# A change to a kernel

A Trainium2 kernel in raw Bass. Each change is traced through the code before it is run; then its result is given, and at the end why.

## The inputs

From the reference program:

~~~python
D_MODEL = 1024
BATCH = 1
SEQ = 256
DEPTH = 1
ATT_HEADS = 8
ATT_KV_HEADS = 2
ATT_HEAD_DIM = 64
ATT_GROUP = ATT_HEADS // ATT_KV_HEADS
WINDOW = 128
ATT_BLOCK = 128
RET_HEADS = 4
RET_KEY_DIM = 128
RET_VAL_DIM = 256
RET_CHUNK = 128
D_FF = -(-8 * D_MODEL // (3 * 256)) * 256
EPS = 1e-6
ATT_Q_W = ATT_HEADS * ATT_HEAD_DIM
ATT_KV_W = ATT_KV_HEADS * ATT_HEAD_DIM
RET_QK_W = RET_HEADS * RET_KEY_DIM
RET_V_W = RET_HEADS * RET_VAL_DIM
IN_WIDTHS = (ATT_Q_W, ATT_KV_W, ATT_KV_W, RET_QK_W, RET_QK_W, RET_V_W, RET_V_W, D_MODEL, D_MODEL)
D_IN = sum(IN_WIDTHS)
CHUNK = 64
MIX_A_WIDTH = D_MODEL // 2
MIX_B_WIDTH = D_MODEL - MIX_A_WIDTH
A_GROUPS = 8
A_GROUP_DIM = MIX_A_WIDTH // A_GROUPS
A_BLOCK = 128
B_HEADS = 8
B_HEAD_DIM = MIX_B_WIDTH // B_HEADS
B_LEFT_CHUNKS = 8
B_BAND = (B_LEFT_CHUNKS + 1) * CHUNK
REL_CLIP = 128
PEER_HEADS = 8
PEER_NKEYS = 128
PEER_EXPERTS = PEER_NKEYS * PEER_NKEYS
PEER_QDIM = 256
PEER_HALF = PEER_QDIM // 2
PEER_TOPK = 16
def setup_inputs(seed=0):
    out = dict(first_inputs(seed))
    for name, value in second_inputs(seed + 1).items():
        if name != "x":
            out[name + "_2"] = value
    return out
def setup_inputs(seed=0):
    import zlib
    import numpy as np
    out = dict(_drawn_inputs(seed))
    spreads = {}
    factors = {'norm_mix': 3.041,
     'att_sinks': 9.862,
     'ret_gn_gain': 6.869,
     'norm_ffn': 3.694,
     'ln_mix_g_2': 3.991,
     'gmlp_norm_g_2': 20.04,
     'q_norm_g_2': 8.0,
     'k_norm_g_2': 8.0,
     'rel_bias_2': 22.477,
     'ln_ffn_g_2': 64.0,
     'gmlp_b_s_2': 3.485}
    for name, (base, spread) in spreads.items():
        noise = np.random.default_rng([zlib.crc32(name.encode()), seed]).standard_normal(out[name].shape)
        drawn = base * np.exp(spread * noise) if base else spread * noise
        out[name] = __import__('jax').numpy.asarray(drawn.astype(out[name].dtype))
    for name, factor in factors.items():
        out[name] = (out[name] * factor).astype(out[name].dtype)
    return out
~~~

## The kernel

This version passes the check below. Parts that the changes do not touch are left out, as marked.

~~~python
import math
from contextlib import ExitStack
import concourse.bass as bass
# ... lines 4 to 10 stand in the diff
    ALU, ACT, AX = mybir.AluOpType, mybir.ActivationFunctionType, mybir.AxisListType
    ds = bass.ds
    P = 128
    S, D = x.shape[1], x.shape[2]
    TB = S // P
    KD = D // P
    EPS = 1e-6
    MASKED = -1e30
    HEADS, KV_HEADS, HD = 8, 2, 64
    GROUP = HEADS // KV_HEADS
    RH, RK, RV = 4, 128, 256
    FF = w_gate.shape[2]
    IN2 = w_in_2.shape[2]
    HALF = D // 2
# ... lines 25 to 27 left out
    CHUNK = 512
    AQ, AK, AV, RQ, RKO, RVO = 0, 512, 640, 768, 1280, 1792
# ... lines 30 to 33 left out
    RET_SCALE = RK ** -0.5
    HD_SCALE = HD ** -0.5
    C_IN, C_ATT, C_RET, C_OUT, C_FF, C_DOWN, C_IN2, C_OUT2, C_QUERY, C_END = 0, 12, 14, 16, 18, 29, 40, 45, 47, 51
    N_FF = FF // 256
    assert N_FF == C_DOWN - C_FF == C_IN2 - C_DOWN
    def numbered(*groups):
        at, first = 0, {}
# ... lines 41 to 44 left out
    TR = numbered(("q_att", 2), ("k_att", 1), ("ret_qk", 4), ("p_att", 6),
# ... lines 46 to 56 left out
    NORM = numbered(("norm2", 1), ("norm3", 1), ("norm4", 1))
# ... lines 58 to 65 left out
    PROBS_AT = {(b, h0 + h): 4 * n + h * (b + 1) for n, (b, h0, hn) in enumerate(SCORE_JOBS) for h in range(hn)}
    G_RET, G_BS, G_Q, G_K, G_MIX, G_COLS = 0, 8, 16, 17, 18, 32
    SC_MIX, SC_AQ, SC_FFN, SC_FINAL, SC_IN2, SC_PEER, SC_COLS = 0, 2, 4, 6, 8, 10, 12
    SCALES = numbered(("norm1", 1), ("norm2", 2), ("final", 1), ("norm4", 2))
    RING = 8
# ... lines 71 to 74 left out
    with ctx:
        def sb(name, shape, dt=f32):
            return ctx.enter_context(nc.sbuf_tensor(name, shape, dt))
        def sem(name):
            return ctx.enter_context(nc.semaphore(name))
        RAW, BIG, ARENA = 4 * 2048, TB * IN1 + 512, 12288
        AT_RAW = 0
        AT_BIG = AT_RAW + RAW
        AT_ARENA = AT_BIG + BIG
# ... lines 84 to 88 left out
        ctx.enter_context(nc.sbuf_tensor("slab", [P, SLAB], f32))
        def at(name, offset, shape, dt=f32):
            return nc.alloc_sbuf_tensor_at(name, shape, dt, offset=slab_at + 4 * offset)
        x_sb = sb("x_sb", [P, TB, D])
# ... lines 93 to 97 left out
        w_split = [w_both[:, i] for i in range(2)]
        last_raw = at("last_raw", AT_W, [P, 2, 4, 1024])
        raw = at("raw", AT_RAW, [P, 2, 2, 2048])
        query_hi_at = at("query_hi", AT_RAW + 4096, [P, 4, 2, CHUNK], f32r)
        late_raw = at("late_raw", AT_LATE, [P, 4, 2, CHUNK])
        uv_at = [AT_BIG + 2 * D * i for i in range(4)] + [AT_ARENA + 8192, AT_SPARE, AT_BIG + 10240, AT_ARENA + 2048]
        uv_ring = [at(f"uv_ring{i}", uv_at[i], [P, 2 * D]) for i in range(RING)]
# ... lines 105 to 111 stand in the diff
        gate_row = at("gate_row", AT_BIG + 11264, [P, HALF])
        junk = at("junk", AT_ARENA, [P, 8, CHUNK])
        probs_of = [at("probs0", AT_ARENA, [P, HEADS, P])[:], at("probs1", AT_ARENA + 1024, [P, HEADS, 2 * P])[:]]
# ... lines 115 to 121 left out
        ffT = [at("ffT_hi", AT_ARENA, [P, 22, S], f32r), at("ffT_lo", AT_ARENA + 22 * S, [P, 22, S], f32r)]
# ... lines 123 to 136 left out
        ident = sb("ident", [P, P])
        scales = sb("scales", [P, SC_COLS])
        xT = xn[:].rearrange("p a b -> p (a b)").rearrange("p (k t) -> p k t", k=KD)
        neg_dist = at("neg_dist", AT_LATE + 3072, [P, 2 * P])
# ... lines 141 to 146 stand in the diff
        sinks = sb("sinks", [P, HEADS])
        iota16 = sb("iota16", [P, TOPK])
# ... lines 149 to 151 left out
        ss = sb("ss", [P, 32])
# ... lines 153 to 162 left out
        T = AT_BIG + 8192
# ... lines 164 to 184 left out
        hid = [sb(f"hid{i}", [P, TOPK]) for i in range(2)]
        hid_g = [sb(f"hid_g{i}", [P, TOPK]) for i in range(2)]
        wgt = [sb(f"wgt{i}", [P, TOPK]) for i in range(2)]
        gemm = [ctx.enter_context(nc.psum_tensor(f"gemm{i}", [P, CHUNK], f32)) for i in range(4)]
        trb = [ctx.enter_context(nc.psum_tensor(f"trb{i}", [P, CHUNK], f32)) for i in range(2)]
        mmb = [ctx.enter_context(nc.psum_tensor(f"mmb{i}", [P, CHUNK], f32)) for i in range(2)]
# ... lines 191 to 196 stand in the diff
        w_landed = [[sem(f"w_landed{p}{h}") for h in range(2)] for p in range(2)]
        hi_ready, lo_ready = sem("hi_ready"), sem("lo_ready")
# ... lines 199 to 201 left out
        w_used = sem("w_used")
        g_filled = [sem("g_filled0"), sem("g_filled1")]
        g_free = [sem(f"g_free{i}") for i in range(4)]
        tr_hi = sem("tr_hi")
        tr_filled = sem("tr_filled")
# ... lines 207 to 211 left out
        normed = sem("normed")
# ... lines 213 to 238 left out
            def link(self, ins):
                self.put(ins)
                self.settle()
# ... lines 242 to 247 left out
        def landed(c):
            ffn_so_far = len([k for k in range(C_FF, C_DOWN) if k % 2 == c % 2 and k <= c])
            return 16 * (c // 2 + 1) + 16 * ffn_so_far
# ... lines 251 to 360 left out
        def _(pool):
# ... lines 362 to 375 left out
            pool.wait_ge(w_landed[0][1], 16)
            pool.dma_start(rel_ext[:, 127:127 + REL], rel_bias_2[0]).then_inc(rel_loaded, 16)
# ... lines 378 to 383 left out
            pool.wait_ge(rel_stored, 16)
            pool.wait_ge(tr_filled, TR["merged"] + 4)
# ... lines 386 to 392 stand in the diff
            pool.wait_ge(qk_normed, TB)
            pool.dma_start(keys_t[:], peer_keys_t).then_inc(keys_landed, 16)
            LAST = TB * PEER_HEADS - 1
            def gather(k, par, width=2 * D):
# ... lines 397 to 401 left out
            for k in range(TOPK):
                pool.wait_ge(row_free, k + 1)
                if k == 0:
                    pool.wait_ge(g_filled[1], RIGHT_FILLED)
                if k == 2:
                    pool.wait_ge(g_filled[1], LEFT_FILLED)
                if k == 6:
                    pool.wait_ge(g_filled[1], FILLED_FIRST)
# ... lines 410 to 422 left out
            for k in range(TOPK):
                pool.wait_ge(row_free, LAST * TOPK + k + 1)
                gather(k, 1, 2 * D if k < APART else D)
            for k in range(APART, TOPK):
                nc.gpsimd.indirect_dma_start(
                    out=uv_ring[k % RING][:, D:2 * D], out_offset=None, in_=peer_uv,
                    element_offset=D, in_offset=bass.IndirectOffsetOnAxis(ap=expert[1][:, k:k + 1], axis=0),
                ).then_inc(v_landed[k - APART], 16)
# ... lines 431 to 437 stand in the diff
                    if prev is not None:
                        if q < 3:
                            act.wait_ge(w_used, prev * 3 + (q + 1))
                        else:
# ... lines 442 to 448 stand in the diff
                cols = slice(half * CHUNK, (half + 1) * CHUNK)
                nc.scalar.activation(junk[:, 4 + 2 * b + half if spill is None else spill, :], x_sb[:, b, cols], ACT.Square, scale=D ** -0.5,
# ... lines 451 to 463 left out
            def tile_out(c, par, b, dst, func=ACT.Copy, scale=1.0, width=CHUNK):
                act.wait_ge(g_filled[b], c + 1)
                nc.scalar.activation(dst, gemm[2 * par + b][:, 0:width], func, scale=scale).then_inc(g_free[2 * par + b], 1)
            def pairs_out(c, par, dst, scale):
                for b in range(TB):
                    act.wait_ge(g_filled[b], c + 1)
# ... lines 470 to 603 left out
            def ff_hi(f, par):
                p = (TR["ff"] + par) % 2
                act.wait_ge(tr_filled, f + (TR["ff"] + 1))
                nc.scalar.activation(ffT[0][:, ds(f * 2, 2), :].rearrange("p k t -> p (k t)"), trb[p][:], ACT.Copy).then_inc(tr_hi, 1)
# ... lines 608 to 621 left out
            hi_at(C_DOWN + 1, n=512)
            ff_hi(10, 0)
            nc.scalar.preload_act_table(ACT.Sqrt)
            for n in range(2, 4):
                hi_at(C_DOWN + n, n=512)
# ... lines 627 to 633 stand in the diff
                                     scale=D ** -0.5, accum_out=ss[:, at + 2 * b + half:at + 2 * b + half + 1]).then_inc(squared, 1)
# ... lines 635 to 653 stand in the diff
            def in2_pairs_out(n):
                pairs_out(C_IN2 + n, n % 2, lambda b: proj2[:, b, IN2_COLS[n]:IN2_COLS[n] + CHUNK], scale_of(SC_IN2))
            def key_columns(b):
                tr_out_copy(TR["qk_band"] + 2 * b + 1, kT2[:, :, b * P:(b + 1) * P], scale=gains[:, G_K:G_K + 1])
            def qk_squares(n):
# ... lines 659 to 685 stand in the diff
                    tr_out_copy(P_BAND[n], probs_t[:, 4 * n:4 * n + 4, :])
            def gmlp_u(b):
                tile_out(C_IN2 + 4, 0, b, proj2[:, b, 0:HALF], ACT.Gelu_apprx_tanh, scale=scales[:, SC_IN2 + b:SC_IN2 + b + 1])
            def out2_hi(quarters):
                for q in quarters:
                    act.wait_ge(w_landed[1][q // 2], landed(C_OUT2))
                    nc.scalar.activation(out2_split[0][q][:], raw[:, 1, q // 2, (q % 2) * 1024:(q % 2 + 1) * 1024], ACT.Copy).then_inc(out2_hi_ready, 1)
            def out2_main_hi(q):
                hi(C_OUT2 - 1, 0, landed(C_OUT2 + 1), quarters=(q,))
            def first_hi(quarters):
                for q in quarters:
                    act.wait_ge(w_landed[1][q // 2], landed(C_QUERY))
                    nc.scalar.activation(first_split[0][q][:], query_raw(0, q, FIRST_COLS), ACT.Copy).then_inc(first_hi_ready, 1)
            def query_hi(n, quarters):
                for q in quarters:
                    if n < 2:
                        act.wait_ge(w_landed[(C_QUERY + n) % 2][q // 2], landed(C_QUERY + n))
                    else:
                        act.wait_ge((third_landed if n == 2 else fourth_landed)[q], 16)
                    if n == 1:
                        act.wait_ge(lo_ready, 4 * M_SECOND + q + 1)
                    elif q < 3:
                        act.wait_ge(w_used, 3 * (M_SECOND + n - 1) + q + 1)
                    else:
                        act.wait_ge(g_filled[1], FILLED_SECOND + n - 1 if n else RIGHT_FILLED)
# ... lines 711 to 834 left out
            weigh(TB * PEER_HEADS - 1, 1, 1, exp_next=False)
        @block.vector
# ... lines 837 to 847 stand in the diff
                for n in jobs:
                    half, b = job_of(name, n)
                    t = TR[name] + n
                    dve.wait_ge(tr_hi, SPLIT[name] + n + 1)
                    if gain is None:
                        V.tensor_tensor(hT[1][:, 4 * half:4 * half + 4, b * P:(b + 1) * P], trb[t % 2][:].rearrange("p (k t) -> p k t", k=4),
                                        hT[0][:, 4 * half:4 * half + 4, b * P:(b + 1) * P].bitcast(f32), ALU.subtract).then_inc(tr_out[t % 2], 1)
                    else:
                        for k in range(4):
                            g = gain + 4 * half + k
                            ins = V.scalar_tensor_tensor(out=hT[1][:, 4 * half + k, b * P:(b + 1) * P], in0=trb[t % 2][:, k * P:(k + 1) * P],
                                                         scalar=gains[:, g:g + 1], in1=hT[0][:, 4 * half + k, b * P:(b + 1) * P].bitcast(f32),
                                                         op0=ALU.mult, op1=ALU.subtract)
                        ins.then_inc(tr_out[t % 2], 1)
            def one_lo_columns(name, half, b):
                t = TR[name]
                dve.wait_ge(tr_hi, SPLIT[name] + 1)
                cols = slice(b * P, (b + 1) * P)
                V.tensor_tensor(hT[1][:, 4 * half:4 * half + 4, cols], trb[t % 2][:].rearrange("p (k t) -> p k t", k=4),
                                hT[0][:, 4 * half:4 * half + 4, cols].bitcast(f32), ALU.subtract).then_inc(tr_out[t % 2], 1)
            def copy_out_tr(n, dst, src):
                dve.wait_ge(tr_filled, n + 1)
                V.tensor_copy(dst, src).then_inc(tr_out[n % 2], 1)
            def inverse_root(at, width, job, dst=None, done=None):
# ... lines 872 to 880 left out
                ins = V.tensor_tensor(r if dst is None else dst, r, t, ALU.mult)
# ... lines 882 to 891 left out
            def gained(b, half, row):
                cols = slice(half * CHUNK, (half + 1) * CHUNK)
                V.tensor_tensor(xn[:, b, cols], x_sb[:, b, cols], row[:, cols], ALU.mult).then_inc(normed, 1)
# ... lines 895 to 1088 left out
            def ff_lo(f, par):
                p = (TR["ff"] + par) % 2
                dve.wait_ge(tr_hi, f + (SPLIT["ff"] + 1))
                V.tensor_tensor(ffT[1][:, ds(f * 2, 2), :].rearrange("p k t -> p (k t)"), trb[p][:],
                                ffT[0][:, ds(f * 2, 2), :].rearrange("p k t -> p (k t)").bitcast(f32), ALU.subtract).then_inc(tr_out[p], 1)
# ... lines 1094 to 1103 left out
            lo_at(C_DOWN, n=512)
            ff_up(C_FF + 10, 0)
            ff_lo(9, 1)
            lo_at(C_DOWN + 1, n=512)
            ff_lo(10, 0)
# ... lines 1109 to 1146 stand in the diff
            me.link(V.tensor_tensor(s2, s2, first, ALU.mult))
# ... lines 1148 to 1160 stand in the diff
            for b in range(TB):
                qk = proj2[:, b, D:2 * D].rearrange("p (n h d) -> p n h d", n=2, d=HD)
                each = rstd[:, 0:32].rearrange("p (n b h) -> p n b h", n=2, b=TB)[:, :, b, :]
                V.tensor_tensor(qk, qk, each.unsqueeze(3).to_broadcast([P, 2, HEADS, HD]), ALU.mult).then_inc(qk_normed, 1)
            def query_band(b):
                t = TR["qk_band"] + 2 * b
                dve.wait_ge(tr_filled, t + 1)
                V.tensor_scalar(qT[:, :, b * P:(b + 1) * P], trb[t % 2][:].rearrange("p (i t) -> p i t", i=PAIRS),
                                gains[:, G_Q:G_Q + 1], HD_SCALE, ALU.mult, ALU.mult).then_inc(tr_out[t % 2], 1)
            def band_scores(jobs):
                for n in jobs:
# ... lines 1172 to 1174 left out
                    for h in range(hn):
                        ins = V.tensor_tensor_reduce(out=probs_of[b][:, h0 + h, :], in0=mmb[m % 2][:, h * w:(h + 1) * w],
                                                     in1=rel_toep[:, h0 + h, w - 1::-1] if w < 256 else rel_toep[:, h0 + h, ::-1], scale=1.0, scalar=-3.0e38,
                                                     op0=ALU.add, op1=ALU.max, accum_out=mx[:, b, h0 + h:h0 + h + 1])
                        if h < hn - 1:
                            me.put(ins)
                        else:
                            ins.then_inc(mm_out[m % 2], 1)
            def band_max(b, jobs_out):
# ... lines 1184 to 1210 stand in the diff
                me.link(V.reciprocal(den[:, b, :], den[:, b, :]))
                dve.wait_ge(mm_filled, m + 1)
                V.tensor_tensor(proj2[:, b, D:D + HALF].rearrange("p (h d) -> p h d", h=HEADS), mmb[m % 2][:].rearrange("p (h d) -> p h d", h=HEADS),
                                den[:, b, :].unsqueeze(2).to_broadcast([P, HEADS, HD]), ALU.mult).then_inc(mm_out[m % 2], 1)
            def gate_out(n):
                m = MM["gate"] + n
                dve.wait_ge(mm_filled, MM["gate"] + 2)
                for b in range(TB):
                    ins = V.tensor_tensor(proj2[:, b, HALF + 4 * n * HD:HALF + 4 * (n + 1) * HD].rearrange("p (g c) -> p g c", g=4),
# ... lines 1220 to 1223 left out
                    else:
                        ins.then_inc(mm_out[m % 2], 1)
            def gated(b):
# ... lines 1227 to 1229 left out
                V.tensor_tensor(proj2[:, b, 0:HALF], proj2[:, b, 0:HALF], proj2[:, b, HALF:D], ALU.mult).then_inc(gated_ready, 1)
# ... lines 1231 to 1475 left out
        def _(pe):
# ... lines 1477 to 1484 left out
            def tr_ready(n):
                pe.wait_ge(tr_out[n % 2], n // 2 + 1)
            def mm_ready(n):
                pe.wait_ge(mm_out[n % 2], n // 2 + 1)
            def turn(n, sources, rows=P):
                bank = tr_bank(n)
                for i, src in enumerate(sources):
                    last = nc.tensor.transpose(bank[0:rows, i * P:i * P + src.shape[0]], src, ident[0:src.shape[0], 0:src.shape[0]])
                last.then_inc(tr_filled, 1)
            def three(bank, act_k, w, b, first, last):
                cols = slice(b * P, (b + 1) * P)
                nc.tensor.matmul(bank, act_k[0][:, cols], w[0], start=first, stop=False)
                nc.tensor.matmul(bank, act_k[0][:, cols], w[1], start=False, stop=False)
                return nc.tensor.matmul(bank, act_k[1][:, cols], w[0], start=False, stop=last)
# ... lines 1499 to 1503 left out
            def product(c, par, free_at, lhs=hT, k_tiles=KD, width=CHUNK, before={}, ready=None, by_tile=False):
                per = k_tiles // 4
                for q, b in [(q, b) for b in range(TB) for q in range(4)] if by_tile else [(q, b) for q in range(4) for b in range(TB)]:
                    if (q, b) in before:
                        before[q, b]()
                    if b == 0:
                        pe.wait_ge(lo_ready, c * 4 + (q + 1))
# ... lines 1511 to 1514 left out
                    for j in range(per):
                        k = q * per + j
                        last = three(gemm[2 * par + b][:, 0:width], [a[:, k, :] for a in lhs],
                                     [w[:, q, j * width:(j + 1) * width] for w in w_split], b, k == 0, k == k_tiles - 1)
                    done(q, b, last)
            def product_at(c, **kw):
                product(c, c % 2, c // 2, **kw)
            def columns(name, source, jobs):
                for n in jobs:
                    half, b = job_of(name, n)
                    rows = source(n, half, b)
                    turn(TR[name] + n, [rows[:, i * P:(i + 1) * P] for i in range(4)])
            def columns_ready(name):
                def wait(q, b):
                    if q % 2 == 0:
                        tr_ready(TR[name] + [n for n in range(4) if job_of(name, n) == (q // 2, b)][0])
                return wait
            def norm_columns(name, b):
                def rows(n, half, b):
# ... lines 1534 to 1539 stand in the diff
            for n in range(WARM):
                nc.tensor.matmul(trb[0][:, 0:P], ident[:], ident[:], start=True, stop=True)
            product_at(0, ready=first_columns)
# ... lines 1543 to 1551 left out
            def scores(name, keys, jobs=range(6)):
                for n in jobs[::2]:
                    b, h0, hn = SCORE_JOBS[n]
                    banks, w = [mm_bank(MM[name] + n + g) for g in range(2)], (b + 1) * P
                    for h in range(hn):
                        for g in range(2):
                            rows = slice(g * HD, (g + 1) * HD)
                            last = nc.tensor.matmul(banks[g][:, h * w:(h + 1) * w], qT[rows, h0 + h, b * P:(b + 1) * P], keys(rows, h0 + h)[:, 0:w],
                                                    start=True, stop=True)
                            if h == hn - 1:
                                last.then_inc(mm_filled, 1)
# ... lines 1563 to 1617 left out
            def ret_out(heads):
# ... lines 1619 to 1622 left out
                for h in heads:
# ... lines 1624 to 1626 left out
                    for c in range(TB):
                        last = nc.tensor.matmul(bank[:, c * RV:(c + 1) * RV], ret_s[:, h, c, :], proj[:, c, RVO + h * RV:RVO + (h + 1) * RV],
                                                start=True, stop=(c == 0))
                    last = nc.tensor.matmul(bank[:, RV:2 * RV], ret_qk[:, h, 0, P:2 * P], state[:, h, :], start=False, stop=True)
# ... lines 1631 to 1650 left out
            n_ff = TR["ff"]
            def ff_rows_turned(i, par):
# ... lines 1653 to 1655 left out
                pe.wait_ge(tr_out[p], i + (n_ff + par) // 2)
                for fk in range(2):
                    for b in range(TB):
                        at = fk * S + b * P
                        last = nc.tensor.transpose(trb[p][:, at:at + P], ff_rows[:, par, b, fk * P:(fk + 1) * P], ident[:])
                last.then_inc(tr_filled, 1)
            product_at(C_FF, by_tile=True, ready=columns_ready("norm2"), before={(3, 0): norm_columns("norm2", 1)})
            with pe.Fori(0, 5) as i:
                product(i * 2 + (C_FF + 1), 1, i + (C_FF + 1) // 2)
# ... lines 1665 to 1677 stand in the diff
                    if q == 0 and f > 0:
                        tr_ready(n_ff + f)
# ... lines 1680 to 1693 stand in the diff
                if not is_k:
                    pe.wait_ge(qk_normed, b + 1)
                at = D + HALF * is_k
# ... lines 1697 to 1708 left out
            def band_values(b, heads=range(HEADS)):
# ... lines 1710 to 1715 left out
                for h in heads:
                    for kb in range(b + 1):
                        last = nc.tensor.matmul(bank[:, h * HD:(h + 1) * HD], probs_t[:, PROBS_AT[b, h] + kb, :],
                                                proj2[:, kb, 2 * D + h * HD:2 * D + (h + 1) * HD], start=(kb == 0), stop=(kb == b))
                if HEADS - 1 in heads:
                    last.then_inc(mm_filled, 1)
            def gate():
                pe.wait_ge(gate_v_ready, TB)
                pe.wait_ge(ws_masked, 1)
                for n in range(2):
                    bank = mm_bank(MM["gate"] + n)
                    for g in range(4):
                        at = HALF + (4 * n + g) * HD
                        last = nc.tensor.matmul(bank[:, g * P:(g + 1) * P], ws_t[:, 4 * n + g, :], proj2[:, :, at:at + HD], start=True, stop=True)
                    last.then_inc(mm_filled, 1)
            def mixed_columns(half, b):
                if half == 0:
                    pe.wait_ge(gated_ready, b + 1)
                else:
# ... lines 1735 to 1741 stand in the diff
                (0, 1): lambda: (gate(), turn_band_probs((2, 3))), (1, 1): lambda: mixed_columns(1, 0), (2, 1): lambda: mixed_columns(0, 0),
                (3, 1): lambda: turn_band_probs((4, 5))})
            def steps(bank, w, q, b, ks=(0, 1)):
                for j in ks:
                    last = three(bank, [a[:, 2 * q + j, :] for a in hT], [w(i, q, j) for i in range(2)], b, q == 0 and j == 0, q == 3 and j == 1)
                return last
            def filled(q, b, ins):
                if q == 3:
                    ins.then_inc(g_filled[b], 1)
# ... lines 1751 to 1757 left out
            def out2_b(q, b):
                pe.wait_ge(lo_ready, 4 * C_OUT2 + q + 1)
# ... lines 1760 to 1823 left out
            for i in range(2):
                last = nc.tensor.matmul(bank[:, i * P:(i + 1) * P], qpT[:, 2 + i, 0:P], keys_t[:, 2 + i, :], start=True, stop=True)
# ... lines 1826 to 1828 left out
            def add_rows(b, i, begin=False, end=False, after={}, first=0, rows=TOPK, at=0):
                for k in range(first, first + rows):
# ... lines 1831 to 1834 left out
                    for n in range(1 if last_head and k >= APART else 2):
                        last_row = (APART - 1 if n else TOPK - 1) if last_head else TOPK - 1
                        last = nc.tensor.matmul(gemm[2 * b + n][:], diag[k % 4][:], uv_ring[k % RING][:, D + n * CHUNK:D + (n + 1) * CHUNK],
# ... lines 1838 to 1859 left out
            with pe.Fori(0, 3) as i:
                add_rows(0, i, rows=RING, at=6 * TOPK)
            add_rows(0, 0, end=True, first=RING, rows=RING, at=(PEER_HEADS - 1) * TOPK + RING)
            for b in range(TB):
                pe.wait_ge(g_free[2 + b], FREED_SECOND[b] + 3)
            add_rows(1, 0, begin=True, rows=RING)
            with pe.Fori(0, 2 * PEER_HEADS - 2) as i:
# ... lines 1867 to 1873 stand in the diff
    import concourse.bacc as bacc
    from concourse.bass_utils import run_bass_kernel_spmd
# ... lines 1876 to 1881 stand in the diff
                                np.asarray(inputs["norm_mix"]).reshape(8, 128)], axis=0).T
    x_t = np.asarray(inputs["x"])[0].reshape(256, 8, 128).transpose(2, 1, 0).reshape(128, 2048)
    laid["x_t"] = np.concatenate([np.pad(gain_cols, ((0, 0), (0, 6))), x_t], axis=1)
# ... lines 1885 to 1894 left out
~~~

## The check

Each version is built for the chip and then run in the instruction-level simulator with its race detector on. The run must end, and the outputs must be finite and agree with the reference within bounds. A version can fail by a data race, a semaphore race, a deadlock, NaN or inf, wrong values, a read of memory that it has not written, or a refusal by the build. The simulator fills memory that was never written with NaN and refuses most reads of bytes that still belong to an earlier tile. The race detector takes semaphore waits and drains, with what follows from them, as order. Queue order serves between TensorE's matmuls and transposes, except in the row-tile case below; on another engine it does not order a compute instruction's write after an earlier compute instruction's read, whatever the distance. It also counts as data races, when nothing orders them, two engines on one PSUM bank and 32-partition quadrant, reads included; two matmuls from different row tiles of one tiling mode into one bank and quadrant; and two Pool instructions in which different Q7 cores both read or both write the same 16 partitions, the cores being counted from each operand's start partition. A wait on an engine's compute instruction covers its earlier compute instructions. Most reads of SBUF or PSUM bytes last written under another tensor's name are refused, padding included.

## Change 1, to the kernel above

~~~diff
--- before.py
+++ after.py
@@ -4,7 +4,7 @@
 from concourse import mybir
 def two_block_kernel(
     nc, x, x_t, w_in, att_sinks, w_att_o, w_ret_o, w_out, norm_ffn, w_gate, w_up, w_down,
-    final_norm, ln_mix_g_2, w_in_2, gmlp_norm_g_2, gmlp_ws_t, rel_bias_2,
+    final_norm, seam_cols, w_in_2, gmlp_norm_g_2, gmlp_ws_t, rel_bias_2,
     w_out_2, ln_ffn_g_2, peer_w_query_2, peer_keys_t, peer_uv, out,
 ):
     f32, f32r, u32 = mybir.dt.float32, mybir.dt.float32r, mybir.dt.uint32
@@ -105,7 +105,6 @@
         proj = at("proj", AT_BIG, [P, TB, IN1])
         proj2 = at("proj2", AT_BIG, [P, TB, IN2])
         ffn_row = at("ffn_row", AT_BIG + 2048, [P, D])
-        mix2_row = at("mix2_row", AT_BIG + 3072, [P, D])
         rel_toep = at("rel_toep", AT_BIG + TB * IN2, [P, HEADS, 256])
         final_row = at("final_row", AT_BIG + 7168, [P, D])
         peer_row = at("peer_row", AT_BIG + 10240, [P, D])
@@ -141,6 +140,7 @@
         age = at("age", AT_LATE + 3328, [P, P])
         q_pos = at("q_pos", AT_LATE + 3456, [P, P])
         k_age = sb("k_age", [P, 1])
+        seam = sb("seam", [P, 2, KD])
         decay_t = at("decay_t", AT_SPARE, [P, RH, P])
         decay_q = at("decay_q", AT_SPARE + 512, [P, RH, P])
         decay_k = sb("decay_k", [P, RH])
@@ -191,6 +191,7 @@
         x_landed, ident_made = [sem("x_landed0"), sem("x_landed1")], sem("ident_made")
         aux_landed, sinks_landed = sem("aux_landed"), sem("sinks_landed")
         ffn_landed, late_landed = sem("ffn_landed"), sem("late_landed")
+        seam_ready = sem("seam_ready")
         toep_landed, toep_masked, qk_squared = sem("toep_landed"), sem("toep_masked"), sem("qk_squared")
         xt_landed, w_first = [sem(f"xt_landed{i}") for i in range(3)], [sem("w_first0"), sem("w_first1")]
         xt_hi, xt_split, scale_ready, ws_masked = sem("xt_hi"), sem("xt_split"), sem("scale_ready"), sem("ws_masked")
@@ -386,7 +387,8 @@
             pool.dma_start(ws_t[:], gmlp_ws_t).then_inc(aux_landed, 16)
             pool.dma_start(ffn_row[:], norm_ffn[0].partition_broadcast(P)).then_inc(ffn_landed, 16)
             pool.dma_start(rel_toep[:], bass.AP(tensor=rel_dram, offset=P, ap=[[1, P], [512, HEADS], [1, 256]])).then_inc(toep_landed, 16)
-            for dst, src in ((final_row, final_norm), (mix2_row, ln_mix_g_2[0]), (gate_row, gmlp_norm_g_2[0]), (peer_row, ln_ffn_g_2[0])):
+            pool.dma_start(seam[:].rearrange("p a k -> p (a k)"), seam_cols).then_inc(late_landed, 16)
+            for dst, src in ((final_row, final_norm), (gate_row, gmlp_norm_g_2[0]), (peer_row, ln_ffn_g_2[0])):
                 pool.dma_start(dst[:], src.partition_broadcast(P)).then_inc(late_landed, 16)
             pool.wait_ge(toep_landed, 16)
             nc.gpsimd.memset(rel_toep[0:64, :, 0:64], MASKED).then_inc(toep_masked, 1)
@@ -431,7 +433,7 @@
         @block.scalar
         def _(act):
             nc.scalar.preload_act_table(ACT.Sqrt)
-            def hi(prev, par, landed_at, n=1024, quarters=range(4)):
+            def hi(prev, par, landed_at, n=1024, quarters=range(4), weighed=False):
                 for q in quarters:
                     if q % 2 == (prev is None):
                         act.wait_ge(w_landed[par][q // 2], landed_at)
@@ -442,7 +444,14 @@
                             act.wait_ge(g_filled[1], prev + 1)
                     if prev is None and q % 2 == 0:
                         act.wait_ge(w_first[q // 2], 16)
-                    nc.scalar.activation(w_split[0][:, q, 0:n], raw[:, par, q // 2, (q % 2) * n:(q % 2 + 1) * n], ACT.Copy).then_inc(hi_ready, 1)
+                    if weighed:
+                        for j in range(2):
+                            at_raw = (2 * (q % 2) + j) * CHUNK
+                            ins = nc.scalar.activation(w_split[0][:, q, j * CHUNK:(j + 1) * CHUNK], raw[:, par, q // 2, at_raw:at_raw + CHUNK], ACT.Copy,
+                                                       scale=seam[:, 0, 2 * q + j:2 * q + j + 1])
+                        ins.then_inc(hi_ready, 1)
+                    else:
+                        nc.scalar.activation(w_split[0][:, q, 0:n], raw[:, par, q // 2, (q % 2) * n:(q % 2 + 1) * n], ACT.Copy).then_inc(hi_ready, 1)
             def hi_at(c, **kw):
                 hi(c - 1, c % 2, landed(c), **kw)
             def squares(b, half, spill=None):
@@ -627,7 +636,13 @@
             with act.Fori(0, 3) as i:
                 for j in range(2):
                     hi(i * 2 + (C_DOWN + 3 + j), (C_DOWN + 4 + j) % 2, i * 16 + landed(C_DOWN + 4 + j), n=512)
-            hi_at(C_DOWN + 10, n=512)
+            last = C_DOWN + 10
+            for q in range(4):
+                if q % 2 == 0:
+                    act.wait_ge(w_landed[last % 2][q // 2], landed(last))
+                nc.scalar.activation(w_split[0][:, q, CHUNK:2 * CHUNK], raw[:, last % 2, q // 2, (q % 2) * CHUNK:(q % 2 + 1) * CHUNK], ACT.Copy).then_inc(hi_ready, 1)
+            def in2_hi(n, **kw):
+                hi_at(C_IN2 + n, weighed=True, **kw)
             def squares_of(b, half, at, ready, count):
                 act.wait_ge(ready, count)
                 nc.scalar.activation(junk[:, at + 2 * b + half, :], x_sb[:, b, half * CHUNK:(half + 1) * CHUNK], ACT.Square,
@@ -635,19 +650,19 @@
             def root_at(at, job):
                 act.wait_ge(var_ready, job + 1)
                 nc.scalar.activation(sd[:, at:at + TB], var[:, at:at + TB], ACT.Sqrt).then_inc(sd_ready, 1)
-            hi_at(C_IN2, quarters=(0, 1))
             hi_columns("norm3", (0, 1))
-            hi_at(C_IN2, quarters=(2, 3))
+            act.wait_ge(seam_ready, 1)
+            in2_hi(0, quarters=(0, 1, 2, 3))
             hi_columns("norm3", (2, 3))
             for b in range(TB):
                 for half in range(2):
                     squares_of(b, half, 0, g_free[2 * half + b], (C_IN2 - 2 + half) // 2 + 1)
             root_at(0, RS["final"])
-            hi_at(C_IN2 + 1, quarters=(0,))
+            in2_hi(1, quarters=(0,))
             for b in range(TB):
                 for half in range(2):
                     squares_of(b, half, 4, final_ready, 2 * b + half + 1)
-            hi_at(C_IN2 + 1, quarters=(1,))
+            in2_hi(1, quarters=(1,))
             root_at(2, RS["final"] + 1)
             def in2_out(n, func=ACT.Copy):
                 chunk_out(C_IN2 + n, n % 2, lambda b: proj2[:, b, IN2_COLS[n]:IN2_COLS[n] + CHUNK], func, scale=scale_of(SC_IN2))
@@ -659,27 +674,27 @@
                 for b in range(TB):
                     act.wait_ge(g_free[2 * n + b], (C_IN2 + n) // 2 + 1)
                     nc.scalar.activation(sq[:, n, b, :], proj2[:, b, IN2_COLS[n]:IN2_COLS[n] + CHUNK], ACT.Square).then_inc(qk_squared, 1)
-            hi_at(C_IN2 + 1, quarters=(2, 3))
+            in2_hi(1, quarters=(2, 3))
             scaled("final", 1)
             in2_pairs_out(0)
-            hi_at(C_IN2 + 2, quarters=(0, 1, 2))
+            in2_hi(2, quarters=(0, 1, 2))
             qk_squares(0)
-            hi_at(C_IN2 + 2, quarters=(3,))
+            in2_hi(2, quarters=(3,))
             in2_pairs_out(1)
             qk_squares(1)
             root("band", 32)
-            hi_at(C_IN2 + 3)
+            in2_hi(3)
             in2_out(2, ACT.Gelu_apprx_tanh)
             for b in range(TB):
                 act.wait_ge(g_free[b], (C_IN2 + 2) // 2 + 1)
                 nc.scalar.activation(xn[:, b, 0:HALF], proj2[:, b, HALF:D], ACT.Square, accum_out=ss[:, b:b + 1]).then_inc(squared, 1)
             key_columns(0)
-            hi_at(C_IN2 + 4, quarters=(0,))
+            in2_hi(4, quarters=(0,))
             key_columns(1)
-            hi_at(C_IN2 + 4, quarters=(1,))
+            in2_hi(4, quarters=(1,))
             root("gate", TB)
             softmax_exp(2, 0)
-            hi_at(C_IN2 + 4, quarters=(2, 3))
+            in2_hi(4, quarters=(2, 3))
             in2_out(3)
             def probs_columns(jobs):
                 for n in jobs:
@@ -837,11 +852,19 @@
         def _(dve):
             me = Steps(dve, dve_step)
             V = nc.vector
-            def lo(prev, par, n=1024, quarters=range(4)):
+            def lo(prev, par, n=1024, quarters=range(4), weighed=False):
                 for q in quarters:
                     dve.wait_ge(hi_ready, prev * 4 + (q + 5) if prev is not None else q + 1)
-                    V.tensor_tensor(w_split[1][:, q, 0:n], raw[:, par, q // 2, (q % 2) * n:(q % 2 + 1) * n],
-                                    w_split[0][:, q, 0:n].bitcast(f32), ALU.subtract).then_inc(lo_ready, 1)
+                    if weighed:
+                        for j in range(2):
+                            cols, at_raw = slice(j * CHUNK, (j + 1) * CHUNK), (2 * (q % 2) + j) * CHUNK
+                            ins = V.scalar_tensor_tensor(out=w_split[1][:, q, cols], in0=raw[:, par, q // 2, at_raw:at_raw + CHUNK],
+                                                         scalar=seam[:, 0, 2 * q + j:2 * q + j + 1], in1=w_split[0][:, q, cols].bitcast(f32),
+                                                         op0=ALU.mult, op1=ALU.subtract)
+                        ins.then_inc(lo_ready, 1)
+                    else:
+                        V.tensor_tensor(w_split[1][:, q, 0:n], raw[:, par, q // 2, (q % 2) * n:(q % 2 + 1) * n],
+                                        w_split[0][:, q, 0:n].bitcast(f32), ALU.subtract).then_inc(lo_ready, 1)
             def lo_at(c, **kw):
                 lo(c - 1, c % 2, **kw)
             def lo_columns(name, jobs=range(4), gain=None):
@@ -1109,38 +1132,42 @@
             with dve.Fori(0, 4) as i:
                 for j in range(2):
                     lo(i * 2 + (C_DOWN + 1 + j), (C_DOWN + 2 + j) % 2, n=512)
-            lo_at(C_DOWN + 10, n=512)
             dve.wait_ge(late_landed, 4 * 16)
-            me.link(V.tensor_tensor(mix2_row[:], mix2_row[:], final_row[:], ALU.mult))
+            V.tensor_tensor(seam[:, 0, :], seam[:, 0, :], seam[:, 1, :], ALU.mult).then_inc(seam_ready, 1)
+            last = C_DOWN + 10
+            for q in range(4):
+                dve.wait_ge(hi_ready, 4 * last + q + 1)
+                V.tensor_tensor(w_split[1][:, q, CHUNK:2 * CHUNK], raw[:, last % 2, q // 2, (q % 2) * CHUNK:(q % 2 + 1) * CHUNK],
+                                w_split[0][:, q, CHUNK:2 * CHUNK].bitcast(f32), ALU.subtract).then_inc(lo_ready, 1)
+            def in2_lo(n, **kw):
+                lo_at(C_IN2 + n, weighed=True, **kw)
             dve.wait_ge(aux_landed, 16)
             V.memset(ws_t[64:P, :, 0:64], 0.0).then_inc(ws_masked, 1)
-            def down_in(b):
+            def down_in(b, halves=range(2)):
                 dve.wait_ge(g_filled[b], C_IN2)
-                for n in range(2):
+                for n in halves:
                     xs = x_sb[:, b, n * CHUNK:(n + 1) * CHUNK]
                     V.tensor_tensor(xs, gemm[2 * n + b][:], xs, ALU.add).then_inc(g_free[2 * n + b], len([c for c in range(C_DOWN, C_IN2) if c % 2 == n]))
-                for n in range(2):
-                    dve.wait_ge(g_free[2 * n + b], (C_IN2 - 2 + n) // 2 + 1)
-                    gained(b, n, mix2_row)
             def times_gain(b):
+                dve.wait_ge(tr_filled, TR["norm3"] + 2 * b + 2)
                 for n in range(2):
                     cols = slice(n * CHUNK, (n + 1) * CHUNK)
                     V.tensor_tensor(x_sb[:, b, cols], x_sb[:, b, cols], final_row[:, cols], ALU.mult).then_inc(final_ready, 1)
             down_in(0)
-            lo_at(C_IN2, quarters=(0,))
             lo_columns("norm3", (0, 1))
-            lo_at(C_IN2, quarters=(1,))
-            down_in(1)
-            lo_at(C_IN2, quarters=(2, 3))
+            in2_lo(0, quarters=(0, 1, 2))
+            down_in(1, (0,))
+            in2_lo(0, quarters=(3,))
+            down_in(1, (1,))
             lo_columns("norm3", (2, 3))
             dve.wait_ge(squared, SQUARES["final"] + 4)
             both_variances(0).then_inc(var_ready, 1)
             for b in range(TB):
                 times_gain(b)
-            lo_at(C_IN2 + 1, quarters=(0,))
+            in2_lo(1, quarters=(0,))
             first, v, s2 = scales[:, SC_FINAL:SC_FINAL + TB], var[:, 2:2 + TB], newton[:, 4:4 + TB]
             inverse_root(0, TB, RS["final"], dst=first)
-            lo_at(C_IN2 + 1, quarters=(1,))
+            in2_lo(1, quarters=(1,))
             dve.wait_ge(squared, SQUARES["final"] + 8)
             me.link(V.tensor_tensor(s2, ss[:, 4:8:2], ss[:, 5:8:2], ALU.add))
             me.link(V.tensor_tensor(s2, s2, first, ALU.mult))
@@ -1148,13 +1175,13 @@
             V.tensor_scalar(v, s2, EPS, None, ALU.add).then_inc(var_ready, 1)
             inverse_root(2, TB, RS["final"] + 1, dst=s2)
             V.tensor_tensor(scales[:, SC_IN2:SC_IN2 + TB], s2, first, ALU.mult).then_inc(scale_ready, 1)
-            lo_at(C_IN2 + 1, quarters=(2, 3))
-            lo_at(C_IN2 + 2, quarters=(0, 1, 2))
+            in2_lo(1, quarters=(2, 3))
+            in2_lo(2, quarters=(0, 1, 2))
             def head_squares(n):
                 dve.wait_ge(qk_squared, TB * (n + 1))
                 me.link(V.tensor_reduce(ss[:, 16 * n:16 * n + 16], sq[:, n].rearrange("p b (h d) -> p (b h) d", d=HD), axis=AX.X, op=ALU.add))
             head_squares(0)
-            lo_at(C_IN2 + 2, quarters=(3,))
+            in2_lo(2, quarters=(3,))
             head_squares(1)
             V.tensor_scalar(var[:, 0:32], ss[:, 0:32], 1.0 / HD, EPS, ALU.mult, ALU.add).then_inc(var_ready, 1)
             inverse_root(0, 32, RS["band"])
@@ -1184,27 +1211,27 @@
                 for p in range(2):
                     dve.wait_ge(mm_out[p], (MM["s_band"] + jobs_out) // 2)
                 V.tensor_scalar(neg_mx[:, b, :], mx[:, b, :], -1.0, None, ALU.mult).then_inc(max_ready, 1)
-            lo_at(C_IN2 + 3, quarters=(0,))
+            in2_lo(3, quarters=(0,))
             dve.wait_ge(toep_masked, 1)
             query_band(0)
-            lo_at(C_IN2 + 3, quarters=(1,))
+            in2_lo(3, quarters=(1,))
             query_band(1)
             dve.wait_ge(squared, SQUARES["gate"] + 2)
             V.tensor_scalar(var[:, 0:TB], ss[:, 0:TB], 1.0 / HALF, EPS, ALU.mult, ALU.add).then_inc(var_ready, 1)
-            lo_at(C_IN2 + 3, quarters=(2, 3))
+            in2_lo(3, quarters=(2, 3))
             band_scores((0, 1))
             band_max(0, 2)
-            lo_at(C_IN2 + 4, quarters=(0,))
+            in2_lo(4, quarters=(0,))
             band_scores((2, 3))
-            lo_at(C_IN2 + 4, quarters=(1,))
+            in2_lo(4, quarters=(1,))
             inverse_root(0, TB, RS["gate"])
             for b in range(TB):
                 V.scalar_tensor_tensor(out=proj2[:, b, HALF:D], in0=proj2[:, b, HALF:D], scalar=rstd[:, b:b + 1], in1=gate_row[:],
                                        op0=ALU.mult, op1=ALU.mult).then_inc(gate_v_ready, 1)
             band_scores((4, 5))
-            lo_at(C_IN2 + 4, quarters=(2,))
+            in2_lo(4, quarters=(2,))
             band_max(1, 6)
-            lo_at(C_IN2 + 4, quarters=(3,))
+            in2_lo(4, quarters=(3,))
             def band_out(b):
                 m = MM[f"o_band_{b}"]
                 dve.wait_ge(exp_done, TB * HEADS + 1 + (b + 1) * HEADS)
@@ -1534,6 +1561,11 @@
                     pe.wait_ge(normed, 4 * NORM[name] + n + 1)
                     return xn[:, b, half * CHUNK:(half + 1) * CHUNK]
                 return lambda: columns(name, rows, (2 * b, 2 * b + 1))
+            def seam_columns(b, halves=range(2)):
+                def rows(n, half, b):
+                    pe.wait_ge(g_free[2 * half + b], (C_IN2 - 2 + half) // 2 + 1)
+                    return x_sb[:, b, half * CHUNK:(half + 1) * CHUNK]
+                columns("norm3", rows, [2 * b + half for half in halves])
             def first_columns(q, b):
                 pe.wait_ge(xt_split, 2 * q + 2)
             pe.wait_ge(ident_made, 1)
@@ -1665,13 +1697,12 @@
                 ff_rows_turned(i, 0)
                 product(i * 2 + (C_FF + 2), 0, i + (C_FF + 2) // 2)
                 ff_rows_turned(i, 1)
-            for f in range(N_FF):
+            for f in range(N_FF - 2):
                 c = C_DOWN + f
-                last_f = f == N_FF - 1
                 quarters = (1, 0, 2, 3) if f == 0 else range(4)
                 if f == 0:
                     tr_ready(n_ff)
-                for q, b in [(q, b) for b in range(TB) for q in range(4)] if last_f else [(q, b) for q in quarters for b in range(TB)]:
+                for q, b in [(q, b) for q in quarters for b in range(TB)]:
                     k, n = q // 2, q % 2
                     if b == 0:
                         pe.wait_ge(lo_ready, 4 * c + q + 1)
@@ -1680,14 +1711,29 @@
                     if f == 0 and k == 0:
                         pe.wait_ge(g_free[2 * n + b], C_DOWN // 2 + (1 - n))
                     last = three(gemm[2 * n + b][:], [a[:, 2 * f + k, :] for a in ffT], [w[:, q, 0:CHUNK] for w in w_split], b,
-                                 f == 0 and k == 0, last_f and k == 1)
+                                 f == 0 and k == 0, False)
                     if f > 0 or q > 1:
                         done(q, b, last)
                     elif q == 0 and b == TB - 1:
                         last.then_inc(w_used, 2)
                 if f == 0:
                     ff_rows_turned(5, 0)
-            product_at(C_IN2, by_tile=True, ready=columns_ready("norm3"), before={(0, 0): norm_columns("norm3", 0), (2, 0): norm_columns("norm3", 1)})
+            for b in range(TB):
+                for f, q in [(f, q) for f in (9, 10) for q in range(4)] if b == 0 else [(f, q) for q in range(4) for f in (9, 10)]:
+                    k, n = q // 2, q % 2
+                    if b == 0:
+                        pe.wait_ge(lo_ready, 4 * (C_DOWN + f) + q + 1)
+                        if q == 0:
+                            tr_ready(n_ff + f)
+                    cols = slice((f - 9) * CHUNK, (f - 8) * CHUNK)
+                    last = three(gemm[2 * n + b][:], [a[:, 2 * f + k, :] for a in ffT], [w[:, q, cols] for w in w_split], b, False, f == 10 and k == 1)
+                    if f == 10 and q == 3:
+                        last.then_inc(g_filled[b], 2)
+                    elif f == 10 and b == TB - 1:
+                        last.then_inc(w_used, 1 if q else 4)
+                    if b == 1 and f == 10 and q == 0:
+                        seam_columns(0)
+            product_at(C_IN2, by_tile=True, ready=columns_ready("norm3"), before={(3, 0): lambda: seam_columns(1, (0,)), (0, 1): lambda: seam_columns(1, (1,))})
             product_at(C_IN2 + 1)
             product_at(C_IN2 + 2)
             def turn_band(b, is_k):
@@ -1735,7 +1781,7 @@
                     mm_ready(MM[f"o_band_{b}"])
                 turn(TR[f"mixed_{half}{b}"], [proj2[:, b, D * half + i * P:D * half + (i + 1) * P] for i in range(4)])
             def norm4_columns(half, b):
-                pe.wait_ge(normed, 4 * NORM["norm4"] + 2 * b + half + 1)
+                pe.wait_ge(normed, 4 * (NORM["norm4"] - 1) + 2 * b + half + 1)
                 turn(TR[f"norm4_{half}{b}"], [xn[:, b, half * CHUNK + i * P:half * CHUNK + (i + 1) * P] for i in range(4)])
             product_at(C_IN2 + 4, by_tile=True, before={
                 (0, 0): lambda: score_band((4, 5)), (1, 0): lambda: turn_band_probs((0, 1)), (3, 0): lambda: band_values(0),
@@ -1867,7 +1913,7 @@
                 add_rows(1, i, rows=RING, at=RING)
             add_rows(1, 0, end=True, first=RING, rows=RING, at=ROWS - RING)
 NAMES = ["x", "x_t", "w_in", "att_sinks", "w_att_o", "w_ret_o", "w_out", "norm_ffn", "w_gate", "w_up", "w_down",
-         "final_norm", "ln_mix_g_2", "w_in_2", "gmlp_norm_g_2", "gmlp_ws_t", "rel_bias_2",
+         "final_norm", "seam_cols", "w_in_2", "gmlp_norm_g_2", "gmlp_ws_t", "rel_bias_2",
          "w_out_2", "ln_ffn_g_2", "peer_w_query_2", "peer_keys_t", "peer_uv"]
 def kernel(**inputs):
     import numpy as np
@@ -1876,6 +1922,7 @@
     laid = dict(inputs)
     laid["peer_keys_t"] = np.asarray(inputs["peer_sub_keys_2"])[0].reshape(16, 128, 128).transpose(2, 0, 1)
     laid["peer_uv"] = np.concatenate([np.asarray(inputs["peer_u_2"])[0], np.asarray(inputs["peer_v_2"])[0]], axis=1)
+    laid["seam_cols"] = np.concatenate([np.asarray(inputs[name]).reshape(8, 128).T for name in ("ln_mix_g_2", "final_norm")], axis=1)
     laid["gmlp_ws_t"] = np.asarray(inputs["gmlp_w_s_2"])[0].transpose(2, 0, 1)
     head_gains = [np.tile(np.asarray(inputs[name]), (1, 2)) for name in ("q_norm_g_2", "k_norm_g_2")]
     gain_cols = np.concatenate([np.asarray(inputs["ret_gn_gain"]).reshape(8, 128), np.asarray(inputs["gmlp_b_s_2"])[0], *head_gains,
~~~

### Trace

1. Hunks in order.
- Signature and `NAMES`: `seam_cols` replaces `ln_mix_g_2`; `mix2_row` goes.
- `seam` [P,2,8] and semaphore `seam_ready` are new.
- Pool: a `seam` DMA replaces the `mix2_row` DMA on `late_landed`.
- ACT: `hi` gains `weighed`; chunk C_DOWN+10 is split into `w_split[0]` columns 512:1024; the order around `norm3` moves.
- DVE: `lo` gains `weighed`; the seam product is new; chunk 10 goes to `w_split[1]` columns 512:1024; `down_in` loses `gained`; `times_gain` gains a wait.
- PE: `seam_columns` is new; the down loop ends at f=8, and f=9 and f=10 run per tile; `norm4_columns` has a new count.
- Host: `seam_cols` is built.

2. Host and DMA. Each vector is reshaped (8,128).T, so the array is [128,16]: columns 0..7 are ln_mix and 8..15 are final. `seam[:,0,k]` on partition p is gain k*128+p. `late_landed` still collects four DMAs (seam, final, gate, peer), and DVE waits for 64, the full count. `seam` adds 64 bytes per partition before padding.

3. Does waiting for `late_landed` before chunk 10's lo hang? The printed Pool waits ahead of those DMAs are `rel_stored` and `tr_filled` at merged+4, both before the FFN. Pool lines 378 to 383 are left out, but their work already preceded the same DMAs. No printed wait needs chunk 10.

4. Who orders the reads of `seam[:,0,:]`? ACT waits for `seam_ready` 1 before `in2_hi(0)`. DVE reads it as a pointer scalar, and the Trainium skill's VectorE page warns that the drain does not make a same-engine read-after-write safe. Each `in2_lo` first waits on `hi_ready`, raised by ACT after `seam_ready`, so the chain returns through a semaphore.

5. Weight indices. `product` uses k = 2q+j at columns j*512. Raw offset is (2*(q%2)+j)*512, the same bytes as (q%2)*1024 + j*512. The scale column 2q+j matches k. The second instruction alone increments, and a wait on it covers the first. An AP scale with Copy is already used by `tile_out`; STT into an f32r output is already used by `lo_columns` with a gain. Legal.

6. Algebra. Before, `xn = x*mix2*final` met plain weights. Now x meets weights times mix*final, and the row scale SC_IN2 is unchanged. `x_sb` still gets `final_row` in `times_gain`, after the transposes.

7. Chunk 10 storage. Columns 512:1024 were last read for C_FF+10 (chunk 28) by PE and by DVE's lo. ACT issues no new `w_used` wait. However, its preceding `hi` for chunk 38 waited for `w_used` 3*37+q+1 and `g_filled[1]` 38, so PE had finished chunk 37, well past chunk 28; PE had itself waited on `lo_ready` for chunk 28. DVE's write waits for `hi_ready` 4*39+q+1, equal to the old 38*4+q+5. Raw offset (q%2)*512 is the old n=512 form, and the landing wait stays on even q.

8. PE counts. After f=8, `g_filled` is 38 and `w_used` 114.
- b=0 runs f9 q0..3, then f10 q0..3, with `lo_ready` waits 4*38+q+1 and 4*39+q+1 in production order; (f10,q3) brings `g_filled[0]` to 40.
- b=1 runs q0: f9, f10, giving `w_used` 118; q1 gives 119; q2 gives 120; q3 gives `g_filled[1]` 40.
- `hi` for chunk 40 waits for 118, 119, 120, then `g_filled[1]` 40. At each value both halves of that quarter have been used by both tiles.

The `done` lines are left out; these totals agree with its consumers.

9. Accumulation. Banks are `gemm[2*(q%2)+b]`. For b=1, bank 1 gets q0f9, q0f10, q2f9, q2f10, with stop on the last; bank 3 likewise with q1 and q3. For b=0, stop falls on f10 q2 and q3. No start flag is repeated. The transposes between them go to `trb`.

10. Do `seam_columns` read finished data? `down_in` increments bring `g_free` to 15+5=20 for half 0 and 14+6=20 for half 1. The waits are 38//2+1=20 and 39//2+1=20. The increment sits on the `x_sb` write. ACT's next increment of those banks follows PE's own product, so nothing else can meet 20.

11. Is hT written too early? Tile 0's columns are now written while PE still reads `ffT` for b=1. hT's address is left out. But `ff_hi` fills `ffT` while the C_FF products still read hT, so the two cannot share bytes. `junk` does overlay `ffT_hi`; its squares come after `hi_columns("norm3", (2, 3))`, fed by transposes after the whole down product.

12. Deadlock around the seam.
- DVE: seam product, lo chunk 10, `down_in(0)` (needs `g_filled[0]` 40), then `lo_columns` 0,1. Those need ACT's split, which needs PE's `seam_columns(0)` after b=1 q0; that needs `g_free` 20 from `down_in(0)`, already issued.
- ACT: `hi_columns` 0,1, then in2 quarters 0..3; q3 needs PE to finish b=1, which needs no new lo.
- DVE: lo q0..2, bank 1, lo q3, bank 3.
- PE at (3,0) first wants `g_free[1]`, supplied before lo q3; at (0,1) it wants `g_free[3]`, supplied after lo q3. Then `columns_ready` wants norm3+2, from DVE's following `lo_columns(2,3)`.

The chain is acyclic.

13. PSUM. DVE reads gemm 0 and 2 while PE writes 1 and 3, then reads 1 while tile 0 writes 0. Banks are separate. Reuse is at `g_free` 20, from `c//2` for chunks 40 and 41.

14. `times_gain` writes `x_sb` after `tr_filled` norm3+2b+2 and after `squared` final+4, covering PE's and ACT's reads. DVE's own earlier write is ordered by the same waits.

15. `normed`. Four norm3 increments vanish. norm2 gives 4, so norm4 starts at 4*(2-1)=4, as the new wait says. No other printed wait counts past norm2. ACT's gate squares into `xn` follow the long-finished norm2 transposes. The removed `g_free` waits in `down_in` protected only `gained`.

16. `mix2_row` bytes belong to `proj2` (up to 5120 words). Its DMA and reader leave together, so no ordering is lost there.

17. Forecast: nothing found fails. The riskiest new access is the unguarded write of chunk 10 into columns 512:1024, closed by chunk 38's `act.wait_ge(w_used, prev * 3 + (q + 1))`. The remaining doubt is an unseen `normed` wait or overlay.

Verdict before the run: it passes the check (chance of passing: 86 in 100).

### Result

The version passed the check. It also gave the right result on a Trainium2 chip.

## Why change 1 passed

A near version deadlocked:

~~~text
DeadlockException: Deadlock detected!
simulate(): machine quiescent with 25 timeline(s) still parked — deadlock:
  core 0 I-1607: parked on SemWait { wait: SyncWait { sync_type: semaphore, id: 146, ant_name: Some("tr_filled"), wait_mode: sem_ge_imm, wait_value: Some(53), wait_reg: None }, receive_overhead_ns: 8 }
  core 0 I-369: parked on SemWait { wait: SyncWait { sync_type: semaphore, id: 149, ant_name: Some("mm_filled"), wait_mode: sem_ge_imm, wait_value: Some(29), wait_reg: None }, receive_overhead_ns: 0 }
[cut]
~~~

From that version to this one:

~~~diff
--- before.py
+++ after.py
@@ -1782,5 +1782,5 @@
                 turn(TR[f"mixed_{half}{b}"], [proj2[:, b, D * half + i * P:D * half + (i + 1) * P] for i in range(4)])
             def norm4_columns(half, b):
-                pe.wait_ge(normed, 4 * NORM["norm4"] + 2 * b + half + 1)
+                pe.wait_ge(normed, 4 * (NORM["norm4"] - 1) + 2 * b + half + 1)
                 turn(TR[f"norm4_{half}{b}"], [xn[:, b, half * CHUNK + i * P:half * CHUNK + (i + 1) * P] for i in range(4)])
             product_at(C_IN2 + 4, by_tile=True, before={
~~~

The place where the change could most easily have broken is the count on `normed`. Removing `gained(b, n, mix2_row)` from `down_in` takes away four increments (two blocks, two halves). `NORM` still numbers norm2, norm3 and norm4 as 0, 1 and 2.

Norm2 brings the semaphore to 4, and the four norm4 halves bring it to 8. The line `pe.wait_ge(normed, 4 * (NORM["norm4"] - 1) + 2 * b + half + 1)` asks for 5, 6, 7 and 8, one per half.

The near version asked for `4 * NORM["norm4"] + 2 * b + half + 1`, which is 9 to 12. The count never passes 8, so PE stops before the first norm4 transpose. The message shows a wait for `tr_filled` 53 and one for `mm_filled` 29 parked for ever. Likely these are downstream consumers of PE work; PE's own wait is not in the printed part. The differing line is the only edit between the two versions, so the tie to it is firm.

The rule follows from the code and the message: a `sem_ge_imm` wait passes only when the increments made so far add up to at least its value. In the kernel before the change, the four norm3 calls of `gained` supplied the missing increments.

The trace in hindsight. The forecast was right. Step 15 decided it: "norm2 gives 4, so norm4 starts at 4*(2-1)=4" recounts correctly, and the near version fails on exactly that count.

Step 3 is incomplete: "The printed Pool waits ahead of those DMAs are `rel_stored` and `tr_filled`" omits the printed `pool.wait_ge(w_landed[0][1], 16)`, which is also met early.

Step 5's "already used by `tile_out`" is not shown for Copy: its one printed pointer scale goes with Gelu, and the other helper bodies are left out.

Steps 8 and 11 lean on the unseen `done` lines and hT address. The pass leaves no hidden `normed` wait or overlay fault seen by the checker, and the chip run gave the right result.

To carry over. When a change removes instructions that increment a running semaphore, recount every later wait on it, including waits whose value comes from a numbering table that still holds the removed stage.
